# A change to a kernel

A Trainium2 kernel in raw Bass. Each change is traced through the code before it is run; then its result is given, and at the end why.

## The inputs

From the reference program:

~~~python
D_MODEL = 1024
BATCH = 1
SEQ = 256
DEPTH = 2
GRID_W = 64
CTX_LEN = 256
N_BRANCH = 3
BRANCH_W = 1024
Q_BLOCK = 128
EPS = 1e-6
ROPE_BASE = 10000.0
NEG_INF = -1e30
MLA_HEADS = 8
MLA_NOPE = 64
MLA_ROPE = 32
MLA_V = 128
MLA_Q_RANK = 384
MLA_KV_RANK = 256
DIFF_HEADS = 8
DIFF_HD = 64
DIFF_V = 2 * DIFF_HD
SWA_HEADS = 16
SWA_KV_HEADS = 4
SWA_GROUP = SWA_HEADS // SWA_KV_HEADS
SWA_HD = 64
WINDOW = 128
IN_SPLITS = (MLA_Q_RANK, MLA_KV_RANK, MLA_ROPE,
             DIFF_HEADS * 2 * DIFF_HD, DIFF_HEADS * 2 * DIFF_HD, DIFF_HEADS * DIFF_V,
             SWA_HEADS * SWA_HD, SWA_KV_HEADS * SWA_HD, SWA_KV_HEADS * SWA_HD,
             N_BRANCH * BRANCH_W, N_BRANCH * D_MODEL)
D_IN = sum(IN_SPLITS)
DEPTH_2 = 4
N_MIXERS = 3
CHUNK = 128
A_WIDTH = 2 * D_MODEL
A_GROUPS = 8
A_GROUP_DIM = A_WIDTH // A_GROUPS
HEAD_DIM = 128
B_HEADS = D_MODEL // HEAD_DIM
B_PATTERNS = ((128, 1), (512, 4), (2048, 16))
N_B_GROUPS = len(B_PATTERNS)
B_WIDTH = B_HEADS * HEAD_DIM
def setup_inputs(seed=0):
    out = dict(first_inputs(seed))
    for name, value in second_inputs(seed + 1).items():
        if name != "x":
            out[name + "_2"] = value
    return out
def setup_inputs(seed=0):
    import zlib
    import numpy as np
    out = dict(_drawn_inputs(seed))
    spreads = {}
    factors = {'b_mod': 3.304,
     'norm_g': 3.666,
     'mla_q_norm': 8.0,
     'mla_kv_norm': 8.0,
     'diff_subln': 6.383,
     'swa_sink': 8.0,
     'b_q_gain_2': 5.345,
     'b_k_gain_2': 6.35}
    for name, (base, spread) in spreads.items():
        noise = np.random.default_rng([zlib.crc32(name.encode()), seed]).standard_normal(out[name].shape)
        drawn = base * np.exp(spread * noise) if base else spread * noise
        out[name] = __import__('jax').numpy.asarray(drawn.astype(out[name].dtype))
    for name, factor in factors.items():
        out[name] = (out[name] * factor).astype(out[name].dtype)
    return out
~~~

## The kernel

This version passes the check below. Parts that the changes do not touch are left out, as marked.

~~~python
import math
from contextlib import ExitStack
import concourse.bass as bass
import numpy as np
from concourse import mybir
F32 = mybir.dt.float32
F32R = mybir.dt.float32r
ALU = mybir.AluOpType
ACT = mybir.ActivationFunctionType
AX_X = mybir.AxisListType.X
P = 128
D = 1024
KD = D // P
CTX_TILES = (0, 1)
LAT_TILES = (2, 3)
ALL_TILES = CTX_TILES + LAT_TILES
EPS = 1e-6
NEG = -1e30
QR, KVR, ROT, NOPE, MV, MH = 384, 256, 32, 64, 128, 8
MQ = NOPE + ROT
# ... lines 21 to 29 left out
PART_SLOTS = 4
# ... lines 31 to 58 left out
        self.nc, self.ctx, self.known = nc, ctx, known
        self.sems, self.count, self.seen = {}, {}, {}
# ... lines 61 to 64 left out
    def up(self, name, key=None):
        self.count[name] = self.count.get(name, 0) + 1
        self.seen[name, key] = (name, self.count[name])
        return self.sem(name), 1
    def same(self, name, key, other):
        self.seen[name, key] = (other, self.count[other])
    def emptying(self, name, key, job):
        self.seen[name, key] = ("emptied", job)
    def at(self, name, key=None):
        if not self.known:
            return self.sem(name), 1
        other, value = self.known[name, key]
        if other == "emptied":
            return self.emptied(value)
        return self.sem(other), value
# ... lines 80 to 85 left out
    def filled(self, key):
        b, n = self.bank(key)
        return self.sem(f"bank{b}_filled"), n
    def emptied(self, key):
        b, n = self.bank(key)
        return self.sem(f"bank{b}_emptied"), n
    def empties(self, key):
        return self.sem(f"bank{self.bank(key)[0]}_emptied"), 1
class Unit:
    def __init__(self, kind, key, tiles, left, src, rows, col, width, **more):
        self.kind, self.key, self.tiles, self.left, self.width = kind, key, tiles, left, width
        kt = rows // P
        self.chunks = [(src, k, min(KT, kt - k), col, width) for k in range(0, kt, KT)]
        self.kt = kt
        self.more = more
        self.at = []
        self.riders = []
        self.pfirst = self.plast = None
def plan():
    steps, chunks, to_split = [], [], []
    def modulation_unit(l, j):
        return Unit("mod", ("mod", l, j), (0,), ("cond",), ("w_mod", l), D, 512 * j, 512)
    def gemm(*args, **more):
        return place(Unit(*args, **more))
# ... lines 110 to 127 left out
    def with_turn(before):
        n = max(n for n, step in enumerate(steps) if step[0] == "gemm")
        steps[n] = ("gemm", steps[n][1], before)
    steps.append(("condition",))
    steps.append(("norm", 0, ALL_TILES))
    for l in (0, 1):
        qt = ALL_TILES if l == 0 else LAT_TILES
# ... lines 135 to 153 left out
        steps.append(("mla_norm", l, "kv", ALL_TILES))
        steps.append(("turn_c", l, "kv", ALL_TILES))
# ... lines 156 to 171 stand in the diff
        gemm("z", ("z", l, 0, 0), qt, ("h", l), w_in, D, OFF_Z, 512, j=0, l=l, r=0, head=(l, 0, qt))
# ... lines 173 to 192 left out
        pend = []
        for name, col, tiles in (("dq", OFF_DQ, qt), ("dk", OFF_DK, ALL_TILES)):
            for j in range(2):
                pend.append(gemm("rope", (name, l, j), tiles, ("h", l), w_in, D, col + 512 * j, 512, j=j, name=name))
# ... lines 197 to 212 left out
        pend = [gemm("swa_k", ("sk", l), ALL_TILES, ("h", l), w_in, D, OFF_SKV, SKV, name="sk")]
# ... lines 214 to 229 left out
        kind, j = i % 3, i // 3
# ... lines 231 to 304 left out
def key_tiles(t):
    return CTX_TILES if t in CTX_TILES else ALL_TILES
# ... lines 307 to 314 stand in the diff
    with ctx:
        S = Signals(nc, ctx, known)
        steps, chunks, to_split = plan()
        units = [s[1] for s in steps if s[0] == "gemm"]
        top = [(nc.sbuf_base + 63) // 64 * 64]
        def place(name, shape, dt=F32, at=None):
            size = 4 * int(np.prod(shape[1:]))
            where = top[0] if at is None else at
            if at is None:
                top[0] += (size + 31) // 32 * 32
            return nc.alloc_sbuf_tensor_at(name, shape, dt, offset=where)
        X_AT = top[0]
        X = place("x", [P, 4, D])
        H_AT = top[0]
        HH = place("h_high", [P, KD, 512], F32R)
# ... lines 330 to 332 left out
        WH = place("w_high_part", [P, PART_SLOTS, KT, 512], F32R)
        WL = place("w_low_part", [P, PART_SLOTS, KT, 512], F32R)
        MORE = place("w_raw_more", [P, 2 * PART_SLOTS, KT, 512], at=WH_AT)
        STG = place("stage", [P, 3072])
# ... lines 337 to 353 stand in the diff
        V = place("v", [P, 4, D], at=R + 2 * K16)
# ... lines 355 to 361 left out
        MC = place("mla_c", [P, 4, QR + KVR + ROT], at=R + 3 * K16 + 20480)
        CH = place("c_high", [P, 5, 512], F32R, at=R + 3 * K16)
        CL = place("c_low", [P, 5, 512], F32R, at=R + 3 * K16 + 10240)
        XN = place("x_normed", [P, 4, D], at=R + 3 * K16)
# ... lines 366 to 388 left out
        XC = place("c_x", [P, 2, 2048], at=R)
        YC = place("c_y", [P, 2, 2048], at=R + K16)
        MT = place("c_pool_matrix", [P, 4, 384], at=R + 4 * K16)
        IDENT = place("ident", [P, P])
        ONES = place("ones", [P, P])
        CSH = place("rope_hd", [P, 2, 2, 64])
        CSM = place("rope_mla", [P, 2, 2, 32])
# ... lines 396 to 400 left out
        COND = place("cond", [P, KD, 2])
        SIGC = place("cond_sigmoid", [P, KD, 2])
# ... lines 403 to 411 stand in the diff
# ... lines 412 to 419 left out
        STAT = place("stats", [P, 3, 32])
# ... lines 421 to 424 left out
        banks = [ctx.enter_context(nc.psum_tensor(f"bank{b}", [P, 512], F32)) for b in range(8)]
# ... lines 426 to 430 left out
        def stage(n):
            return STG[:, 512 * (n % 4):512 * (n % 4) + 512]
# ... lines 433 to 439 left out
        def ps(key):
            return banks[S.bank(key)[0]]
        def q_low(l, r, h, n, t):
# ... lines 443 to 448 stand in the diff
            if l == 0:
# ... lines 450 to 456 stand in the diff
# ... lines 457 to 459 left out
        part_of = {c: n for n, c in enumerate(to_split)}
        summed = {sums.at[m] for u in units for _, sums, m in u.riders}
        first = len(FIRST_LANDING)
        landed_in = list(FIRST_LANDING) + [(c - first) % RAW_SLOTS for c in range(first, len(chunks))]
        def landed_before(c):
# ... lines 465 to 473 stand in the diff
# ... lines 474 to 502 left out
        def left_ready(left, k, t=None):
# ... lines 504 to 526 left out
        def halves(a):
            return a.rearrange("p (a c) -> p a c", a=2)
        def squares(t):
            return QT[:, :, P * t:P * t + P]
# ... lines 531 to 537 stand in the diff
                return KH[:, 0:4, cols], k_low(l, 2, 0, 4, cols), None
# ... lines 539 to 543 left out
        def chunk_src(c):
            (src, k, kt, col, width) = chunks[c]
            w = dram[src[0]]
            for i in src[1:]:
                w = w[i]
            return w[P * k:P * (k + kt), col:col + width].rearrange("(k p) n -> p k n", p=P)
# ... lines 550 to 552 left out
        def _(sp):
            def rows(name, src, at, count, which):
                sp.dma_start(ROWS[at:at + count, which, :], src).then_inc(S.sem("cond_landed"), 16)
            def weights(c):
                before = landed_before(c)
                if before is not None:
                    sp.wait_ge(*S.at("w_low" if before in part_of else "mod_added" if before in summed else "w_used",
# ... lines 560 to 566 stand in the diff
            for t in ALL_TILES:
                x = dram["ctx"] if t in CTX_TILES else dram["x"]
                sp.dma_start(X[:, t, :], x[0, P * (t % 2):P * (t % 2) + P, :]).then_inc(S.sem(f"x{t}_landed"), 16)
# ... lines 570 to 577 left out
        def _(pool):
# ... lines 579 to 583 left out
            def mix_maps(l, qt):
# ... lines 585 to 590 left out
                for n, (t, h) in enumerate(todo):
# ... lines 592 to 594 left out
                        weight(n + 1, *todo[n + 1])
# ... lines 596 to 601 stand in the diff
                        hs = slice(8 * g, 8 * g + 8)
# ... lines 603 to 623 left out
            rows("b_k", dram["b_k_gain_2"].rearrange("l g p -> (l g) p"), VEC2["b_k"], 3, 1)
            pool.wait_ge(*S.at("w_low", to_split[1]))
            for n in range(2):
                load(CSM[:, n, :, :], dram["k_rope_mla"][n].rearrange("(t p) f -> p t f", p=P), "rope_mla_landed")
            pool.wait_ge(*S.at("w_low", to_split[9]))
            for n in range(2):
                load(CSH[:, n, :, :], dram["k_rope_hd"][n].rearrange("(t p) f -> p t f", p=P), "tables_landed")
                load(CSB[:, n, :, :], dram["k_rope_b"][n].rearrange("(t p) f -> p t f", p=P), "tables_landed")
            for l in range(2):
# ... lines 633 to 638 stand in the diff
            load(acc_spill, ACC[:, :, :].rearrange("p t d -> p (t d)"), "acc_saved")
            mix_maps(0, ALL_TILES)
            for m in range(2):
                pool.wait_ge(*S.filled(("s", 0, 1, ALL_TILES[-1], DH - 1, m)))
# ... lines 643 to 646 left out
            for h in (SH - 2, SH - 1):
                pool.wait_ge(*S.filled(("s", 0, 2, ALL_TILES[-1], h, 0)))
# ... lines 649 to 654 stand in the diff
            for h in (SH - 2, SH - 1):
# ... lines 656 to 677 left out
            pool.wait_ge(S.sem("small_landed"), 16 * 10)
            pool.wait_ge(S.sem("tables_landed"), 16 * 4)
        @block.tensor
        def _(pe):
# ... lines 682 to 687 left out
            def take(pool, key):
                b = POOL[pool][turns[pool] % len(POOL[pool])]
                turns[pool] += 1
                if uses[b]:
                    pe.wait_ge(*S.nth(f"bank{b}_emptied", uses[b]))
                uses[b] += 1
                S.use_bank(key, b, uses[b])
                return b
            def fills(b):
                return S.up(f"bank{b}_filled")
            def once(event):
                sem, value = event
                if (str(sem), value) not in waited:
                    waited.add((str(sem), value))
                    pe.wait_ge(sem, value)
            def turn_late(n, pieces):
                for piece in pieces:
                    late.append((n, piece))
# ... lines 706 to 732 left out
            def gemm(u, turned):
# ... lines 734 to 737 left out
                if u.kind == "mod":
# ... lines 739 to 747 left out
                    if j == 3:
# ... lines 749 to 754 stand in the diff
                    if u.more.get("head") and n == 1:
# ... lines 756 to 771 left out
                    for t in u.tiles:
# ... lines 773 to 784 left out
                        if n == len(u.chunks) - 1:
                            mm.then_inc(*fills(b))
                            if t == u.tiles[-1]:
                                S.same("w_used", c, f"bank{b}_filled")
                        elif t == u.tiles[-1]:
# ... lines 790 to 795 stand in the diff
                raw, landed = landing(c)
                pe.wait_ge(*landed)
# ... lines 798 to 813 left out
            def turn(key, parts, pool="turn", after=()):
                for event in after:
                    once(S.at(*event))
                b = take(pool, key)
                for src, col in parts:
                    p, m = src.shape
                    mm = pe.transpose(banks[b][0:m, col:col + p], src, IDENT[0:p, 0:p])
                mm.then_inc(*fills(b))
# ... lines 822 to 825 left out
            def condition():
                pe.wait_ge(S.sem("cond_landed"), 32)
                pe.wait_ge(S.sem("ident_landed"), 16)
                turn("cond", [(ROWS[0:2 * KD, 2, :], 0)])
                for _ in range(WARM_UP):
                    pe.matmul(banks[POOL["wide"][3]][:, 0:P], IDENT[:, :], IDENT[:, :], start=True, stop=True)
            def small():
                pass
            def modulation(l, j):
                if l or j > 3:
# ... lines 836 to 875 left out
            def turn_c(l, part, tiles):
# ... lines 877 to 882 stand in the diff
                    once(S.at("staged", (u.key, t)))
                    st = stage(stage_no[u.key, t])
# ... lines 885 to 898 stand in the diff
                todo = items(l, r, qt)
                width = VALUE[r]
                for i in range(start, stop or len(todo)):
                    if i < len(todo):
                        t, h = todo[i]
                        nk = P * len(key_tiles(t))
# ... lines 905 to 912 stand in the diff
                            hq, hk = (h, h) if r == 1 else (h // 2, h // 4)
                            q_high, k_high = QH[:, hq, P * t:P * t + P], KH[:, hk, 0:nk]
# ... lines 915 to 1103 left out
            def c_pool(q):
# ... lines 1105 to 1107 left out
                for h in range(2):
                    b = take("turn4", ("turn", "pool", 2 * q + h))
                    for n in range(2):
# ... lines 1111 to 1114 left out
                        mm = pe.matmul(o[:, P:256], XC[:, 1, c:c + P], MT[:, q, 256:384], start=False, stop=True)
                    mm.then_inc(*fills(b))
            def store():
                pass
            todo = dict(gemm=gemm, vectors=vectors, condition=condition, modulation=modulation, norm=norm, small=small,
                        turn_h=turn_h, split_h=split_h, turn_h2=turn_h2, mla_norm=mla_norm, turn_c=turn_c,
                        turn_qk=turn_qk,
                        attend_first=attend_first, attend=attend, head_norm=head_norm, turn_y=turn_y,
                        head_squares=head_squares,
# ... lines 1124 to 1130 left out
        def _(act):
# ... lines 1132 to 1141 left out
            def link(ins):
                ins.then_inc(*S.up("scalar_step"))
                act.wait_ge(*S.nth("scalar_step", S.count["scalar_step"]))
# ... lines 1145 to 1198 left out
            def take_out(u, t):
                w = u.width
                for key in ((u.key, t),):
                    src = ps(key)
                    if u.kind == "update":
# ... lines 1204 to 1210 left out
                        if j == 1 and t == u.tiles[-1]:
                            last.then_inc(*S.up("squares", 1 if l == 0 else "final"))
                            prepare(u.plast + PART_SLOTS + 1)
                        continue
                    if u.kind in ("add", "branch", "c_g"):
# ... lines 1216 to 1223 stand in the diff
                        off = u.more["off"]
                        nc.scalar.copy(MC[:, t, off:off + w], src[:, 0:w]).then_inc(*S.empties(key))
                    elif u.kind == "mla_q":
                        st = stage(stage_no[key])
                        nc.scalar.copy(st[:, 0:w], src[:, 0:w]).then_inc(*S.empties(key))
# ... lines 1229 to 1243 stand in the diff
                    elif u.kind == "swa_k":
                        st = stage(stage_no[key]).rearrange("p (g d f) -> p g d f", g=4, d=2)
# ... lines 1246 to 1299 left out
            def vectors():
                for n, (dst, rows) in enumerate(((VCOL, NVEC), (VCOL2, NVEC2))):
                    act.wait_ge(*S.filled(("vec", n)))
                    nc.scalar.copy(dst[:, :], ps(("vec", n))[:, 0:rows]).then_inc(*S.empties(("vec", n)))
            def condition():
                act.wait_ge(*S.filled("cond"))
                nc.scalar.copy(CCOL[:, :], ps("cond")[:, 0:2 * KD])
                src = ps("cond")[:, 0:2 * KD].rearrange("p (s k) -> p k s", s=2)
                nc.scalar.activation(SIGC[:, :, :], src, ACT.Sigmoid).then_inc(*S.empties("cond"))
            def small():
                act.wait_ge(*S.at("lam_sums"))
                link(nc.scalar.activation(LAMS[:, :, :], LAMS[:, :, :], ACT.Exp))
                S.same("lam_exp", None, "scalar_step")
# ... lines 1313 to 1376 left out
            def high(key, dst, src, scale=None):
                act.wait_ge(*S.filled(key))
                if scale is None:
                    ins = nc.scalar.activation(dst, src, ACT.Copy)
                else:
                    ins = nc.scalar.activation(dst, src, ACT.Identity, scale=scale)
                ins.then_inc(*S.up("turned_high", key))
# ... lines 1384 to 1408 left out
            def turn_c(l, part, tiles):
                if part == "kv":
                    prepare(by_key[("qc", l)].plast + 2)
                for k in C_PIECES[part]:
# ... lines 1413 to 1418 stand in the diff
# ... lines 1419 to 1600 left out
            def store():
                pass
            by_key = {u.key: u for u in units}
            todo = dict(gemm=gemm, vectors=vectors, condition=condition, modulation=modulation, norm=norm, small=small,
                        turn_h=turn_h, split_h=split_h, turn_h2=turn_h2, mla_norm=mla_norm, turn_c=turn_c,
                        turn_qk=turn_qk,
                        attend_first=attend_first, attend=attend, head_norm=head_norm, turn_y=turn_y,
                        head_squares=head_squares,
# ... lines 1609 to 1615 left out
        def _(dve):
# ... lines 1617 to 1622 left out
            def link(ins):
                ins.then_inc(*S.up("vector_step"))
                dve.wait_ge(*S.nth("vector_step", S.count["vector_step"]))
# ... lines 1626 to 1665 left out
            def low(key, dst, src, hi, scale=None):
                dve.wait_ge(*S.at("turned_high", key))
                if scale is None:
                    ins = v.tensor_tensor(dst, src, hi.bitcast(F32), ALU.subtract)
                else:
                    ins = v.scalar_tensor_tensor(out=dst, in0=src, scalar=scale, in1=hi.bitcast(F32),
                                                 op0=ALU.mult, op1=ALU.subtract)
                ins.then_inc(*S.empties(key))
            def rope(dst, src, n, width, cos, sin, after_last_read=None):
                half = width // 2
                tmp = RT[:, 0:n * width].rearrange("p (n f) -> p n f", n=n)
                cosb = cos.unsqueeze(1).to_broadcast([P, n, width])
                sa = sin[:, 0:half].unsqueeze(1).to_broadcast([P, n, half])
                sb_ = sin[:, half:width].unsqueeze(1).to_broadcast([P, n, half])
                v.tensor_tensor(tmp[:, :, 0:half], src[:, :, half:width], sa, ALU.mult)
                v.tensor_tensor(tmp[:, :, half:width], src[:, :, 0:half], sb_, ALU.mult)
                ins = v.tensor_tensor(dst, src, cosb, ALU.mult)
                if after_last_read is None:
                    link(ins)
                else:
                    ins.then_inc(*S.empties(after_last_read))
                    dve.wait_ge(*S.emptied(after_last_read))
                return v.tensor_tensor(dst, dst, tmp, ALU.add)
# ... lines 1689 to 1705 left out
            def take_out(u, t):
                for key in ((u.key, t),):
                    src = ps(key)
# ... lines 1709 to 1718 stand in the diff
                        view = lambda a: a.rearrange("p (h f) -> p h f", h=8)
                        ins = rope(view(stage(stage_no[key])), view(src[:, :]), 8, 64, CSH[:, 0, t - 2, :],
                                   CSH[:, 1, t - 2, :], after_last_read=key)
                        ins.then_inc(*S.up("staged", key))
# ... lines 1723 to 1730 left out
                        v.tensor_copy(st[:, :, 1, :], st[:, :, 0, :]).then_inc(*S.up("staged", key))
# ... lines 1732 to 1824 left out
                    elif kind == "c_g":
                        dve.wait_ge(*S.filled(key))
                        dve.wait_ge(*S.emptied((("cz", j), t)))
# ... lines 1828 to 1838 stand in the diff
                v.tensor_tensor(turned[:, :, half:width], x[:, :, 0:half], sb_, ALU.mult)
                link(v.tensor_tensor(scaled, x, cos.unsqueeze(1).to_broadcast([P, n, width]), ALU.mult))
                v.tensor_tensor(x, turned, scaled, ALU.add).then_inc(*S.up("staged", key))
                dve.wait_ge(*S.at("staged", key))
# ... lines 1843 to 1849 left out
            def condition():
# ... lines 1851 to 1854 left out
                for half in range(2):
                    ins = v.tensor_tensor(SEL[:, half, :], IDENT[:, 32 * half:32 * half + 2],
                                          IDENT[:, 64 + 32 * half:66 + 32 * half], ALU.add)
                ins.then_inc(*S.up("selection"))
                dve.wait_ge(*S.emptied("cond"))
                src = CCOL[:, :].rearrange("p (s k) -> p k s", s=2)
                v.tensor_tensor(COND[:, :, :], src, SIGC[:, :, :], ALU.mult).then_inc(*S.up("cond"))
            def small():
                dve.wait_ge(S.sem("small_landed"), 16 * 10)
                dve.wait_ge(S.sem("tables_landed"), 16 * 4)
                link(v.tensor_tensor(LAMP[:, :, :, :], LAMV[:, :, 0::2, :], LAMV[:, :, 1::2, :], ALU.mult))
                v.tensor_reduce(LAMS[:, :, :], LAMP[:, :, :, :], AX_X, ALU.add).then_inc(*S.up("lam_sums"))
                dve.wait_ge(*S.at("lam_exp"))
                for l in range(2):
                    lam_init = 0.8 - 0.6 * math.exp(-0.3 * l)
                    link(v.tensor_tensor(NLAM[:, l:l + 1], LAMS[:, l, 1:2], LAMS[:, l, 0:1], ALU.subtract))
                    link(v.tensor_scalar(NLAM[:, l:l + 1], NLAM[:, l:l + 1], -lam_init, None, ALU.add))
                    c = VEC["subln"] + l
                    link(v.tensor_scalar(VCOL[:, c:c + 1], VCOL[:, c:c + 1], 1.0 - lam_init, None, ALU.mult))
                link(v.tensor_scalar(NSINK[:, :, :], SINK[:, :, :], -1.0, None, ALU.mult))
                S.same("small_ready", None, "vector_step")
# ... lines 1876 to 1975 left out
            def turn_h2(i, half):
                if not half:
                    prepare(by_key[last_unit[i]].pfirst + 2 + PART_SLOTS)
                for k in (4 * half, 4 * half + 2):
                    key = ("turn", "h2", i, k // 2)
                    dve.wait_ge(*S.at("turned_high", key))
                    for q in range(2):
                        col = VEC["gain2"] + KD * i + k + q
                        ins = v.scalar_tensor_tensor(out=HL[:, k + q, 0:256], in0=ps(key)[:, 256 * q:256 * q + 256],
# ... lines 1985 to 1989 left out
            def mla_norm(l, part, tiles):
# ... lines 1991 to 1999 left out
                ins.then_inc(*S.up("c_normed", (l, part)))
                if part == "q":
# ... lines 2002 to 2013 stand in the diff
                for k in C_PIECES[part]:
                    key = ("turn", "c", l, k)
# ... lines 2016 to 2032 stand in the diff
                    j = u.more["j"]
# ... lines 2034 to 2290 left out
                        WIDEH[:, k:k + 2, :])
            def store():
                pass
            todo = dict(gemm=gemm, vectors=vectors, condition=condition, modulation=modulation, norm=norm, small=small,
                        turn_h=turn_h, split_h=split_h, turn_h2=turn_h2, mla_norm=mla_norm, turn_c=turn_c,
                        turn_qk=turn_qk,
                        attend_first=attend_first, attend=attend, head_norm=head_norm, turn_y=turn_y,
                        head_squares=head_squares,
# ... lines 2299 to 2309 left out
        cos, sin = np.cos(ang).astype(f), np.sin(ang).astype(f)
# ... lines 2311 to 2356 left out
~~~

## The check

Each version is built for the chip and then run in the instruction-level simulator with its race detector on. The run must end, and the outputs must be finite and agree with the reference within bounds. A version can fail by a data race, a semaphore race, a deadlock, NaN or inf, wrong values, a read of memory that it has not written, or a refusal by the build. The simulator fills memory that was never written with NaN and refuses most reads of bytes that still belong to an earlier tile.

## Change 1, to the kernel above

~~~diff
--- before.py
+++ after.py
@@ -156,16 +156,16 @@
         gemm("mla_c", ("qc", l), qt, ("h", l), w_in, D, OFF_QC, QR, off=0)
         pend = []
         for j in range(4):
-            pend.append(gemm("mla_kv", ("ukv", l, j), ALL_TILES, ("ckv", l), ("mla_w_ukv", l), KVR, 384 * j, 384, j=j))
-            if len(pend) > 1:
-                with_turn(pend.pop(0))
+            gemm("mla_kv", ("ukv", l, j), ("keys", "ctx", "lat"), ("ckv", l), ("mla_w_ukv", l), KVR, 384 * j, 384,
+                 j=j, l=l)
             if j == 0:
                 steps.append(("mla_norm", l, "q", qt))
             if j == 2:
                 steps.append(("turn_c", l, "q", qt))
         for j in range(2):
             pend.append(gemm("mla_q", ("uq", l, j), qt, ("c", l), ("mla_w_uq", l), QR, 384 * j, 384, j=j))
-            with_turn(pend.pop(0))
+            if j:
+                with_turn(pend.pop(0))
         steps.append(("attend_first", l, 0, qt))
         if l == 0:
             steps.append(("small",))
@@ -307,8 +307,6 @@
 def qk_parts(u):
     if u.kind == "mla_q":
         return MQ, 4
-    if u.kind == "mla_kv":
-        return MQ, 2
     return P, 4
 def program(nc, dram, out, known):
     ctx = ExitStack()
@@ -337,17 +335,19 @@
         PTS = place("probs_turned", [P, 1536])
         MODROW = PTS[:, 1024:1280]
         RT = place("rope_tmp", [P, 512])
+        ROT_TMP = place("rope_mla_tmp", [P, 2 * 4 * ROT])
+        Q_PARTS = place("q_parts", [P, 2, 2, P], F32R, at=top[0] - 4 * (512 + 2 * 4 * ROT))
         R = top[0]
         K16 = 16384
         top[0] += 5 * K16
         QT = place("q_turned", [P, 8, 512], at=R)
-        KTT = place("k_turned", [P, 8, 512], at=R + K16)
         QH = place("q_high", [P, 8, 512], F32R, at=R)
         KH = place("k_high", [P, 8, 512], F32R, at=R + K16)
         QL_ACC = place("q_low_by_acc", [P, 8, 512], F32R, at=R + 4 * K16)
         QL_X = place("q_low_by_x", [P, 8, 512], F32R, at=X_AT)
         QL_LAT = place("q_low_lat", [P, 8, 256], F32R, at=X_AT)
         KL_X = place("k_low_by_x", [P, 8, 512], F32R, at=X_AT)
+        KL_Q = place("k_low_by_q", [P, 16, 256], F32R, at=R)
         KL_Y = place("k_low_by_y", [P, 4, 512], F32R, at=R + 3 * K16)
         KL_ACC = place("k_low_by_acc", [P, 4, 512], F32R, at=R + 4 * K16)
         KL_K = place("k_low_by_k", [P, 4, 512], F32R, at=R + K16 + K16 // 2)
@@ -403,9 +403,8 @@
         UNUSED = place("table_results", [P, 32])
         MODV = place("mod_cols", [P, 2, 24, 2])
         HA = place("h_scale", [P, 2, KD, 2])
-        KR = place("k_rot", [P, 4, ROT])
-        LAMV = place("lam_rows", [P, 2, 4, 64], at=X_AT)
-        LAMP = place("lam_products", [P, 2, 2, 64], at=X_AT + 2048)
+        LAMV = place("lam_rows", [P, 2, 4, 64], at=R + 4 * K16)
+        LAMP = place("lam_products", [P, 2, 2, 64], at=R + 4 * K16 + 2048)
         LAMS = place("lam_sums", [P, 2, 2])
         NLAM = place("neg_lam", [P, 2])
         SINK = place("sink", [P, 2, SH])
@@ -443,6 +442,10 @@
             if l:
                 return QL_LAT[:, h:h + n, P * (t - 2):P * (t - 2) + P]
             return (QL_ACC if r == 1 else QL_X)[:, h:h + n, P * t:P * t + P]
+        def mla_k_low(l, h, rows, nk):
+            if l and h > 3:
+                return KL_Q[rows, 4 * (h - 4):4 * (h - 4) + 4:2, :]
+            return KL_X[rows, h, 0:nk]
         def k_low(l, r, h, n, cols):
             if r == 2:
                 return KL_K[:, h:h + n, cols]
@@ -450,7 +453,7 @@
                 return KL_X[:, h:h + n, cols]
             return KL_Y[:, h:h + n, cols] if h < 4 else KL_ACC[:, h - 4:h - 4 + n, cols]
         staged = [(s[1], t) for s in steps if s[0] == "gemm" and s[1].kind in
-                  ("mla_q", "mla_kv", "rope", "swa_k", "b_qk") for t in s[1].tiles]
+                  ("mla_q", "rope", "swa_k", "b_qk") for t in s[1].tiles]
         stage_no = {(u.key, t): n for n, (u, t) in enumerate(staged)}
         busy = [step for step in steps if step[0] not in ("modulation", "small")]
         before_norm = {before[1].key for before, step in zip(busy, busy[1:]) if before[0] == "gemm" and
@@ -465,9 +468,11 @@
             same = [b for b in range(max(0, c - first), c) if landed_in[b] == landed_in[c]]
             return same[-1] if same else None
         last_in_part = [max(c for c in range(first) if landed_in[c] == RAW_SLOTS + n) for n in range(2 * PART_SLOTS)]
+        def parts_of(c):
+            return 2 * chunks[c][2] if chunks[c][0][0] == "mla_w_ukv" else 1
         def landing(c):
             n = landed_in[c]
-            times = landed_in[:c + 1].count(n)
+            times = sum(parts_of(b) for b in range(c + 1) if landed_in[b] == n)
             if n < RAW_SLOTS:
                 return RAW[:, n], (S.sem(f"w_landed{n}"), 16 * times)
             return MORE[:, n - RAW_SLOTS], (S.sem(f"more_landed{n - RAW_SLOTS}"), 16 * times)
@@ -531,7 +536,7 @@
         def items(l, r, qt):
             return [(t, h) for t in qt for h in range(HEADS[r])]
         def by_vector(u, n):
-            return u.kind in ("b_qk", "mla_kv") or (n % 2 == 1 and u.kind == "mla_q")
+            return u.kind == "b_qk" or (n % 2 == 1 and u.kind == "mla_q")
         def parted(u, t):
             l, cols = u.key[1], slice(P * t, P * t + P)
             if u.kind == "swa_k":
@@ -560,7 +565,14 @@
                                      before))
                 _, _, kt, _, width = chunks[c]
                 raw, (landed, _) = landing(c)
-                sp.dma_start(raw[:, 0:kt, 0:width], chunk_src(c)).then_inc(landed, 16)
+                if parts_of(c) == 1:
+                    sp.dma_start(raw[:, 0:kt, 0:width], chunk_src(c)).then_inc(landed, 16)
+                    return
+                src = chunk_src(c).rearrange("p k (h f) -> p k h f", h=2)
+                for a, b, at in ((0, NOPE, 0), (NOPE, NOPE + MV, 2 * NOPE)):
+                    for k in range(kt):
+                        dst = raw[:, k, at:at + 2 * (b - a)].rearrange("p (h f) -> p h f", h=2)
+                        sp.dma_start(dst, src[:, k, :, a:b]).then_inc(landed, 16)
             rows("c_ctx", dram["c_ctx"].rearrange("(k p) -> k p", p=P), 0, KD, 2)
             rows("c", dram["c"].rearrange("a (k p) -> (a k) p", p=P), KD, KD, 2)
             sp.dma_start(IDENT[:, :], dram["k_ident"]).then_inc(S.sem("ident_landed"), 16)
@@ -596,6 +608,29 @@
                     pool.wait_ge(*S.at("map_scaled", (l, t, h)))
                     nc.gpsimd.tensor_tensor(p0, p0, p1, ALU.add).then_inc(*S.up("maps_mixed", (l, t, h)))
                     S.same("probs", (l, 1, t, h), "maps_mixed")
+            def spread_rotated(l):
+                rows = slice(NOPE, MQ)
+                pool.wait_ge(*S.at("rot_split", l))
+                nc.gpsimd.tensor_copy(KH[rows, 1:8, :], KH[rows, 0:1, :].bitcast(F32).to_broadcast([ROT, 7, 512]))
+                for h in range(1, MH):
+                    low = mla_k_low(l, h, rows, 512)
+                    src = KL_X[rows, 0, :].bitcast(F32)
+                    if l and h > 3:
+                        src = src.rearrange("p (a c) -> p a c", a=2)
+                    ins = nc.gpsimd.tensor_copy(low, src)
+                ins.then_inc(*S.up("rot_spread", l))
+            def part_queries(l, qt):
+                todo = items(l, 0, qt)
+                pool.wait_ge(*S.at("c_normed", (l, "q")))
+                for i, (t, h) in enumerate(todo):
+                    q = QT[0:MQ, h, P * t:P * t + P]
+                    high, low = Q_PARTS[0:MQ, i % 2, 0, :], Q_PARTS[0:MQ, i % 2, 1, :]
+                    pool.wait_ge(*S.emptied(("turn", ("uq", l, h // 4), t)))
+                    if i >= 2:
+                        pool.wait_ge(*S.filled(("s", l, 0, *todo[i - 2], 0)))
+                    nc.gpsimd.tensor_copy(high, q).then_inc(*S.up("q_high", (l, i)))
+                    pool.wait_ge(*S.at("q_high", (l, i)))
+                    nc.gpsimd.tensor_tensor(low, q, high.bitcast(F32), ALU.subtract).then_inc(*S.up("q_parted", (l, i)))
             def sliding(l, qt):
                 for t in qt:
                     for g in range(2):
@@ -633,6 +668,8 @@
                 for n, name in enumerate(("diff_lq1", "diff_lk1", "diff_lq2", "diff_lk2")):
                     load(LAMV[:, l, n, :], dram[name][l:l + 1, :].to_broadcast([P, 64]), "small_landed")
                 load(SINK[:, l, :], dram["swa_sink"][l:l + 1, :].to_broadcast([P, SH]), "small_landed")
+            spread_rotated(0)
+            part_queries(0, ALL_TILES)
             for t in ALL_TILES:
                 for j in range(2):
                     pool.wait_ge(*S.emptied((("t", 0, 0, j), t)))
@@ -649,6 +686,8 @@
             for t in ALL_TILES:
                 x = dram["ctx"] if t in CTX_TILES else dram["x"]
                 load(X[:, t, :], x[0, P * (t % 2):P * (t % 2) + P, :], f"x{t}_back")
+            spread_rotated(1)
+            part_queries(1, LAT_TILES)
             mix_maps(1, LAT_TILES)
             load_window(1, LAT_TILES)
             sliding(1, LAT_TILES)
@@ -749,6 +788,9 @@
                         for k in (4, 5):
                             turn(*h_piece(0, k, "turn"))
                     return
+                if u.kind == "mla_kv":
+                    keys_and_values(u)
+                    return
                 for n, (src, k0, kt, col, width) in enumerate(u.chunks):
                     while late and late[0][0] <= n:
                         turn(*late.pop(0)[1])
@@ -790,6 +832,34 @@
                             mm.then_inc(*S.up("w_used", c))
                 if turned and not turns_inside(u):
                     turn_qk(turned)
+            def keys_and_values(u):
+                while late:
+                    turn(*late.pop(0)[1])
+                c = u.at[0]
+                pe.wait_ge(*S.at("w_low", c))
+                slot = part_of[c] % PART_SLOTS
+                keys, values = slice(0, 2 * NOPE), slice(2 * NOPE, u.width)
+                for k in range(u.kt):
+                    once(left_ready(u.left, k))
+                b = take("wide", (u.key, "keys"))
+                for k in range(u.kt):
+                    wh, wl = WH[:, slot, k, keys], WL[:, slot, k, keys]
+                    pe.matmul(banks[b][:, :], wh, CH[:, 3 + k, :], start=(k == 0), stop=False)
+                    pe.matmul(banks[b][:, :], wh, CL[:, 3 + k, :], start=False, stop=False)
+                    mm = pe.matmul(banks[b][:, :], wl, CH[:, 3 + k, :], start=False, stop=(k == u.kt - 1))
+                mm.then_inc(*fills(b))
+                for side, tiles in (("ctx", CTX_TILES), ("lat", LAT_TILES)):
+                    b = take("wide", (u.key, side))
+                    for t in tiles:
+                        o = banks[b][:, 256 * (t % 2):256 * (t % 2) + 256]
+                        for k in range(u.kt):
+                            high, low = left_high_low(u.left, k, t)
+                            wh, wl = WH[:, slot, k, values], WL[:, slot, k, values]
+                            pe.matmul(o, high, wh, start=(k == 0), stop=False)
+                            pe.matmul(o, high, wl, start=False, stop=False)
+                            mm = pe.matmul(o, low, wh, start=False, stop=(k == u.kt - 1))
+                    mm.then_inc(*fills(b))
+                S.same("w_used", c, f"bank{b}_filled")
             def ride(u, n, pool="out"):
                 c = u.at[n]
                 k0 = u.chunks[n][1]
@@ -877,6 +947,10 @@
                 turn_late(3 if part == "kv" else 0,
                           [(("turn", "c", l, k), [(MC[:, t, P * k:P * k + P], P * t) for t in tiles], "turn4",
                             [("c_normed", (l, part))]) for k in C_PIECES[part]])
+                if part == "kv":
+                    rot = slice(QR + KVR - NOPE, QR + KVR + ROT)
+                    turn_late(3, [(("turn", "rot", l), [(MC[:, t, rot], P * t) for t in tiles], "turn4",
+                                   [("k_rot", l)])])
             def turn_qk(u):
                 width, pieces = qk_parts(u)
                 for t in u.tiles:
@@ -885,14 +959,22 @@
                     turn(("turn", u.key, t), [(st[:, width * n:width * n + width], P * n) for n in range(pieces)],
                          "turn4")
             def qk_ready(l, r, t, h):
-                q, k = {0: (("uq", l, h // 4), ("ukv", l, h // 2)), 1: (("dq", l, h // 4), ("dk", l, h // 4)),
+                if r == 0:
+                    once(S.at("q_parted", (l, items(l, 0, ALL_TILES if l == 0 else LAT_TILES).index((t, h)))))
+                    once(S.at("k_parted", (l, h // 2)))
+                    once(S.at("rot_spread", l))
+                    return
+                q, k = {1: (("dq", l, h // 4), ("dk", l, h // 4)),
                         2: (("sq", l, h // 8), ("sk", l))}[r]
                 once(S.emptied(("turn", q, t)))
                 for kt in key_tiles(t):
                     once(S.emptied(("turn", k, kt)))
             def values_ready(l, r, t, h):
                 for kt in key_tiles(t):
-                    once(S.emptied(({0: ("ukv", l, h // 2), 1: ("dv", l, h // 4), 2: ("sv", l)}[r], kt)))
+                    if r == 0:
+                        once(S.emptied((("ukv", l, h // 2), "ctx" if kt in CTX_TILES else "lat")))
+                        continue
+                    once(S.emptied(({1: ("dv", l, h // 4), 2: ("sv", l)}[r], kt)))
             def attend_first(l, r, qt):
                 pass
             def attend(l, r, qt, start=FIRST, stop=None):
@@ -905,8 +987,11 @@
                         qk_ready(l, r, t, h)
                         if r == 0:
                             b = take("turn4" if i < FIRST else "wide", ("s", l, r, t, h, 0))
-                            pe.matmul(banks[b][:, 0:nk], QT[0:MQ, h, P * t:P * t + P], KTT[0:MQ, h, 0:nk],
-                                      start=True, stop=True).then_inc(*fills(b))
+                            high, low = Q_PARTS[0:MQ, i % 2, 0, :], Q_PARTS[0:MQ, i % 2, 1, :]
+                            k_high, kl = KH[0:MQ, h, 0:nk], mla_k_low(l, h, slice(0, MQ), nk)
+                            pe.matmul(banks[b][:, 0:nk], high, k_high, start=True, stop=False)
+                            pe.matmul(banks[b][:, 0:nk], low, k_high, start=False, stop=False)
+                            pe.matmul(banks[b][:, 0:nk], high, kl, start=False, stop=True).then_inc(*fills(b))
                         elif r == 1 or h % 2 == 0:
                             halves = [(h, 0), (h, 1)] if r == 1 else [(h, 0), (h + 1, 0)]
                             two = [take("turn4" if i < FIRST else "wide", ("s", l, r, t, hh, m)) for hh, m in halves]
@@ -1216,8 +1301,9 @@
                         continue
                     if u.kind in ("rope", "swa_k") and t in LAT_TILES:
                         continue
-                    if u.kind == "mla_q" or u.kind == "mla_kv" or u.kind == "b_qk" or \
-                            u.kind in ("rope", "swa_k"):
+                    if u.kind in ("mla_q", "b_qk", "rope", "swa_k") or t == "lat":
+                        if t == "lat":
+                            continue
                         stage_free(act, key)
                     act.wait_ge(*S.filled(key))
                     if u.kind == "mla_c":
@@ -1229,15 +1315,15 @@
                         if t in CTX_TILES:
                             S.emptying("staged", key, key)
                     elif u.kind == "mla_kv":
-                        st = stage(stage_no[key])[:, 0:2 * MQ].rearrange("p (h f) -> p h f", h=2)
-                        kv = src[:, 0:w].rearrange("p (h f) -> p h f", h=2)
                         j = u.more["j"]
-                        act.wait_ge(*S.at("k_rot", u.key[1]))
-                        nc.scalar.copy(V[:, t, 256 * j:256 * j + 256].rearrange("p (h f) -> p h f", h=2),
-                                       kv[:, :, NOPE:NOPE + MV])
-                        nc.scalar.copy(st[:, :, NOPE:MQ], KR[:, t:t + 1, :].to_broadcast([P, 2, ROT]))
-                        nc.scalar.copy(st[:, :, 0:NOPE], kv[:, :, 0:NOPE]).then_inc(*S.empties(key))
-                        S.emptying("staged", key, key)
+                        if t == "keys":
+                            for m in range(2):
+                                last = nc.scalar.activation(KH[0:NOPE, 2 * j + m, :], src[NOPE * m:NOPE * m + NOPE, :],
+                                                            ACT.Copy)
+                            last.then_inc(*S.up("turned_high", key))
+                            continue
+                        nc.scalar.copy(V[:, 0:2, 256 * j:256 * j + 256],
+                                       src.rearrange("p (t f) -> p t f", t=2)).then_inc(*S.empties(key))
                     elif u.kind == "rope":
                         nc.scalar.copy(stage(stage_no[key]), src[:, :]).then_inc(*S.empties(key))
                         S.emptying("staged", key, key)
@@ -1413,6 +1499,8 @@
                     key = ("turn", "c", l, k)
                     col = VEC["q_norm"] + 3 * l + k if k < 3 else VEC["kv_norm"] + 2 * l + k - 3
                     high(key, CH[:, k, P * tiles[0]:512], ps(key)[:, P * tiles[0]:512], scale=VCOL[:, col:col + 1])
+                if part == "kv":
+                    high(("turn", "rot", l), KH[NOPE:MQ, 0, :], ps(("turn", "rot", l))[NOPE:MQ, :])
             def turn_qk(u):
                 for n in range(len(u.tiles)):
                     turn_piece(u, n)
@@ -1709,10 +1797,27 @@
                     kind = u.kind
                     j = u.more.get("j")
                     cols = slice(512 * j, 512 * j + 512) if j is not None else None
-                    if kind == "mla_q" and t in LAT_TILES:
+                    if kind == "mla_kv":
+                        if t == "keys":
+                            l = u.more["l"]
+                            dve.wait_ge(*S.at("turned_high", key))
+                            for m in range(2):
+                                h = 2 * j + m
+                                lo = mla_k_low(l, h, slice(0, NOPE), 512)
+                                hi, k_all = KH[0:NOPE, h, :], src[NOPE * m:NOPE * m + NOPE, :]
+                                if l and h > 3:
+                                    hi, k_all = halves(hi), halves(k_all)
+                                ins = v.tensor_tensor(lo, k_all, hi.bitcast(F32), ALU.subtract)
+                            ins.then_inc(*S.empties(key))
+                            S.emptying("k_parted", (l, j), key)
+                        elif t == "lat":
+                            dve.wait_ge(*S.filled(key))
+                            v.tensor_copy(V[:, 2:4, 256 * j:256 * j + 256],
+                                          src.rearrange("p (t f) -> p t f", t=2)).then_inc(*S.empties(key))
+                    elif kind == "mla_q" and t in LAT_TILES:
                         st = stage(stage_no[key])[:, 0:4 * MQ].rearrange("p (h f) -> p h f", h=4)[:, :, NOPE:MQ]
                         dve.wait_ge(*S.emptied(key))
-                        rope_in_place(st, 4, ROT, CSM[:, 0, t - 2, :], CSM[:, 1, t - 2, :], key)
+                        rope_in_place(st, 4, ROT, CSM[:, 0, t - 2, :], CSM[:, 1, t - 2, :], key, ROT_TMP)
                     elif kind == "rope" and t in LAT_TILES:
                         stage_free(dve, key)
                         dve.wait_ge(*S.filled(key))
@@ -1828,11 +1933,11 @@
                         y = YC[:, t - 2, cols]
                         v.tensor_tensor(y, y, src[:, :], ALU.mult).then_inc(*S.empties(key))
                         S.emptying("wide_gated", (2, t, j), key)
-            def rope_in_place(x, n, width, cos, sin, key):
+            def rope_in_place(x, n, width, cos, sin, key, tmp=RT):
                 half = width // 2
                 size = n * width
-                turned = RT[:, 0:size].rearrange("p (n f) -> p n f", n=n)
-                scaled = RT[:, size:2 * size].rearrange("p (n f) -> p n f", n=n)
+                turned = tmp[:, 0:size].rearrange("p (n f) -> p n f", n=n)
+                scaled = tmp[:, size:2 * size].rearrange("p (n f) -> p n f", n=n)
                 sa = sin[:, 0:half].unsqueeze(1).to_broadcast([P, n, half])
                 sb_ = sin[:, half:width].unsqueeze(1).to_broadcast([P, n, half])
                 v.tensor_tensor(turned[:, :, 0:half], x[:, :, half:width], sa, ALU.mult)
@@ -2002,12 +2107,10 @@
                     return
                 if l == 0:
                     dve.wait_ge(S.sem("rope_mla_landed"), 32)
-                for t in CTX_TILES:
-                    v.tensor_copy(KR[:, t, :], MC[:, t, QR + KVR:])
                 for t in LAT_TILES:
                     x = MC[:, t:t + 1, QR + KVR:]
-                    link(rope(KR[:, t:t + 1, :], x, 1, ROT, CSM[:, 0, t - 2, :], CSM[:, 1, t - 2, :]))
-                S.same("k_rot", l, "vector_step")
+                    rope_in_place(x, 1, ROT, CSM[:, 0, t - 2, :], CSM[:, 1, t - 2, :], ("rot", l, t), ROT_TMP)
+                S.same("k_rot", l, "staged")
             def turn_c(l, part, tiles):
                 if part == "kv":
                     prepare(by_key[("qc", l)].plast + 2)
@@ -2016,17 +2119,14 @@
                     a = P * tiles[0]
                     col = VEC["q_norm"] + 3 * l + k if k < 3 else VEC["kv_norm"] + 2 * l + k - 3
                     low(key, CL[:, k, a:512], ps(key)[:, a:512], CH[:, k, a:512], scale=VCOL[:, col:col + 1])
+                if part == "kv":
+                    key = ("turn", "rot", l)
+                    low(key, KL_X[NOPE:MQ, 0, :], ps(key)[NOPE:MQ, :], KH[NOPE:MQ, 0, :])
+                    S.emptying("rot_split", l, key)
             def turn_qk(u):
                 for n in range(len(u.tiles)):
                     turn_piece(u, n)
             def turn_piece(u, n):
-                if u.kind == "mla_kv":
-                    for t in u.tiles[n:n + 1]:
-                        key = ("turn", u.key, t)
-                        j = u.more["j"]
-                        dve.wait_ge(*S.filled(key))
-                        v.tensor_copy(KTT[0:MQ, 2 * j:2 * j + 2, P * t:P * t + P],
-                                      ps(key)[0:MQ, 0:2 * P].rearrange("p (n c) -> p n c", n=2)).then_inc(*S.empties(key))
                 if u.kind == "mla_q" and n < len(u.tiles) and by_vector(u, n):
                     t = u.tiles[n]
                     key = ("turn", u.key, t)
~~~

### Trace

1. The diff in order.
- `plan`: `mla_kv` units take parts ("keys","ctx","lat"). They leave `pend`, and `with_turn` runs only at `uq` j=1.
- `qk_parts` loses its `mla_kv` case.
- Placement: adds `ROT_TMP`, `Q_PARTS` and `KL_Q`, drops `KTT`.
- `KR` goes; `LAMV` and `LAMP` move from `X_AT` to `R + 4*K16`.
- `mla_k_low` is added; `staged` loses `mla_kv`; `parts_of` feeds the `landing` counts; `by_vector` changes.
- SP splits a `ukv` chunk into 2*kt DMAs.
- Pool gains `spread_rotated` and `part_queries`, called once per layer.
- PE gains `keys_and_values`, the "rot" turn, new ready waits and a three-matmul score.
- ScalarE fills `KH` and the context half of `V`. VectorE fills low keys and the latent half of `V`.
- `rope_in_place` takes `tmp`; `k_rot` becomes a "staged" event; `turn_c` splits "rot"; the `KTT` copy goes.

2. Landing counts. A `ukv` chunk has kt = 256/128 = 2, so `parts_of` gives 4. SP issues 2 column ranges x 2 k = 4 DMAs, each adding 16, so 64. `landing` sums 4 for it and 1 for any other chunk of the slot, then multiplies by 16. The wait is for the full total, which the Trainium skill's DMA page requires. Destination columns are 0..127 for keys and 128..383 for values: 384, the unit's width. The counts agree.

3. Does `Q_PARTS` collide with anything? Its size is 2*2*128*4 = 2048 bytes. Its start is top - 4*(512+256) = top - 3072, the start of `RT`, and it ends where `ROT_TMP` begins. So it shares exactly `RT`. The remaining MLA ropes now use `ROT_TMP`. Pool first waits on `c_normed` (l,"q"), a VectorE increment, which covers earlier VectorE use of `RT`. The `dq` rope waits for a bank filled by a later gemm; its placement against the last MLA scores lies partly in omitted lines. Within the loop, item i=2 reuses buffer 0 after `filled(("s", l, 0, *todo[0], 0))`, and the last item waits on the score two before it. The printed lines show no clash here.

4. Does `KL_Q` damage the queries in layer 1? For h=4 the indices are 0 and 2, flat columns 0..255 and 512..767 of `QT`, which are the context columns of heads 0 and 1. For h=7 they are 12 and 14, heads 6 and 7. Layer 1 queries use columns 256..511 of each head. These are disjoint. Heads 0..3 use `KL_X` bytes 0..8191, the X tiles 0 and 1. The latent X tiles at 8192..16383 stay untouched.

5. In layer 0 `KL_X` takes all 16384 bytes at `X_AT`. That explains why `LAMV` had to leave it. X is loaded again later under `x{t}_back`. The next question is what lives at the new place of `LAMV`.

6. Bytes relative to R, with K16 = 16384:
- `CH` = 49152..59391.
- `CL` starts at 49152 + 10240 = 59392, has 5*512*4 = 10240 bytes, and ends at 69632.
- `LAMV` starts at 65536, has 2*4*64*4 = 2048 bytes, and ends at 67584.
- `LAMP` = 67584..68607.
Inside `CL`, 65536 is offset 6144 = 3*2048. So `LAMV` is exactly `CL[:, 3, :]`, the low part of the first kv piece, and `LAMP` is half of `CL[:, 4, :]`.

7. Who uses `CL[:, 3, :]` in layer 0? VectorE writes it in `turn_c(0,"kv")`: `low(key, CL[:, k, a:512], ...)` for k=3. PE reads it in `keys_and_values` for j=0..3: `CL[:, 3 + k, :]` in the keys part, and again as the low left operand of the values.

8. When is `LAMV` written? Pool issues `load(LAMV[:, l, n, :], ...)` eight times. The last gate before them is `pool.wait_ge(*S.at("w_low", to_split[9]))`, followed by the table loads, which the queue does not wait for. No line between that wait and `for l in range(2)` tests a read of `CL`.

9. Does `w_low` of `to_split[9]` come after those reads? `turn_late(3, ...)` needs a unit with chunk index 3 for D=1024, which suggests KT=2. Then, with no other split units ahead, kv holds 0..3, qc 4..7, `ukv` 8..11. Index 9 is the weight of `ukv` j=1. VectorE's `turn_c` for "kv" calls `prepare(by_key[("qc", l)].plast + 2)`, and 7+2 = 9. That stands before the `low` lines writing `CL`. Splitting weight 9 needs only slot 9 % 4 = 1 released by weight 5, a qc chunk. So the increment can precede both the write of `CL[:, 3, :]` and all four units' reads.

10. If KT were 4, index 9 would be `uq` j=1 and its slot would wait for index 5, `ukv` j=1. Reads by j=2 and j=3 would still be unordered with the load. Other split units placed ahead would only make the gate earlier. Either reading leaves the DMA unordered with PE reads of the same bytes.

11. Does another wait close it? `small_landed` is waited on only in `small`, after `attend_first`, and at the end of Pool's stream. PE does not wait on it before `ukv`, and the loads do not wait on PE's `ukv` reads. Before the change these bytes lay at `X_AT`, outside `CL`. Engines synchronize only through semaphores, as the skill's architecture overview states.

12. `LAMP` is written by VectorE in `small`. By then the PE banks of `ukv` and `uq` feed VectorE work, so it is not the first fault.

13. Remaining places. `spread_rotated` touches partitions 64..95 in SBUF only, legal for Pool. It waits on `rot_split`, the emptying of the "rot" bank by the VectorE subtract, which itself waited on ScalarE's `turned_high`. `KH[NOPE:MQ]` is 32 rows from partition 64, matching the bank rows since the turned slice starts at 384+256-64 = 576 and is 96 wide. PE waits on `rot_spread`, `q_parted` and `k_parted` before a score. Two 256-column groups in a value bank run one after the other, so no open sum is cleared.

14. The layer 0 loads of `LAMV` onto `CL[:, 3, :]` rank first. They are unordered with the VectorE write and the PE reads on every schedule the printed waits allow, so a detector should report them whatever the timing. Wrong keys or wrong lambda would only follow behind that. The forecast is a data race between Pool's DMA loads and the low kv operand.

Verdict before the run: it fails with a data race (chance of passing: 6 in 100).

### Result

The version failed with a data race.

~~~text
RaceCondition: Single-core race (core 0)
WRITE(lam_rows_121) without proper synchronization with prior op READ(c_low_79) which is PE instruction #347, but this WRITE is only synchronized with PE instructions through #321. The current op is SDMA packets on SWDGE queue 0 (qPoolDynamic) engines 0,1,2,3,4,5,6,7,8,9,10,11,12,13,14,15 (#17 on engine 0).
Prior Instruction I-2341 :  PE Matmult out=[dt.float32@bank2_set:[[512, 128], [1, 512]]] in=[dt.float32r@c_low_79_set+1536:[[2560, 128], [1, 512]], dt.float32r@w_high_part_53_set:[[4096, 128], [1, 128]]] start_tensor_calc=False stop_tensor_calc=False tile_size=(128, 128) tile_position=(0, 0) 
Current Instruction I-1371 :  PL DMACopy out=[dt.float32@lam_rows_121_set:[[512, 128], [1, 64]]] in=[dt.float32@in_diff_lq1_dram_set:[[0, 128], [1, 64]]] queue=qPoolDynamic mode=Copy oob_is_err=True cce_op=AluOpType.bypass single_packet=False ant_dge_precooked=False  update:S[small_landed]+=16
~~~

## Trying a fix

Step 6 found this fault. `lam_rows_121` is `LAMV`, loaded by Pool I-1371; `c_low_79` at +1536 is `CL[:, 3, :]`, read by PE #347 (I-2341). Pool's waits cover PE only through #321. The loads need the last layer 0 `ukv` fill; `small_landed` then guards `LAMP` too.

~~~diff
--- before.py
+++ after.py
@@ -665,4 +665,5 @@
                 load(CSH[:, n, :, :], dram["k_rope_hd"][n].rearrange("(t p) f -> p t f", p=P), "tables_landed")
                 load(CSB[:, n, :, :], dram["k_rope_b"][n].rearrange("(t p) f -> p t f", p=P), "tables_landed")
+            pool.wait_ge(*S.filled((("ukv", 0, 3), "lat")))
             for l in range(2):
                 for n, name in enumerate(("diff_lq1", "diff_lk1", "diff_lq2", "diff_lk2")):
~~~

The last `ukv` fill follows every PE read of `CL[:, 3:5]` in layer 0, and PE waited for VectorE's low writes before those reads. Pool's later `spread_rotated` and `part_queries` serve only scores, which come after `ukv`, so the printed order shows no waiting cycle. No count or space total changes. The risks are a second race hidden by the first, such as `KL_X` over `X`, or a user of the region at `R + 4 * K16` in left-out lines. Chance of passing: 70 in 100.

The patched version failed with a data race.

~~~text
RaceCondition: Serialization hazard (Pool instruction with Q7 core 4 writing SBUF partitions 64-79 then Pool instruction with Q7 core 0 writing SBUF partitions 64-79): the earlier instruction is Pool instruction #5 and engine Pool is only synchronized with Pool instructions through #4 when the current instruction issues; two Q7 cores both reading, or both writing, the same 16 SBUF partitions at the same time can corrupt data and hang the Pool engine (seen on trn2 hardware). Make the Pool engine wait for the earlier instruction's completion before it issues the current one.
Earlier instruction:
I-1351 :  PL Memset out=[dt.float32@ones_108_set:[[128, 128], [1, 128]]] mode=Const constant=1065353216  update:S[ones]++1
Current instruction:
[cut]
~~~

### A second try, on top of the first

The first race is gone, and one that it hid shows. Earlier Pool #5 (I-1351) is the `ones_108` memset, with Q7 core 4 on partitions 64-79; Pool is synchronized only through #4. The current instruction is cut, but core 0 on 64-79 fits an operand that starts at 64, as in `spread_rotated`: `slice(NOPE, MQ)`, added by the change. `part_queries` starts at 0, so it repeats the slip behind the spread, and layer 1 likely has it there too. A repair can put a Pool completion wait before and after each spread. The first `q_high` copy is already followed by one, so the spread can go there, with a wait for `rot_spread` behind it. No scratch tile or event from a left-out line is needed.

~~~diff
--- before.py
+++ after.py
@@ -631,4 +631,7 @@
                     nc.gpsimd.tensor_copy(high, q).then_inc(*S.up("q_high", (l, i)))
                     pool.wait_ge(*S.at("q_high", (l, i)))
+                    if i == 0:
+                        spread_rotated(l)
+                        pool.wait_ge(*S.at("rot_spread", l))
                     nc.gpsimd.tensor_tensor(low, q, high.bitcast(F32), ALU.subtract).then_inc(*S.up("q_parted", (l, i)))
             def sliding(l, qt):
@@ -670,5 +673,4 @@
                     load(LAMV[:, l, n, :], dram[name][l:l + 1, :].to_broadcast([P, 64]), "small_landed")
                 load(SINK[:, l, :], dram["swa_sink"][l:l + 1, :].to_broadcast([P, SH]), "small_landed")
-            spread_rotated(0)
             part_queries(0, ALL_TILES)
             for t in ALL_TILES:
@@ -688,5 +690,4 @@
                 x = dram["ctx"] if t in CTX_TILES else dram["x"]
                 load(X[:, t, :], x[0, P * (t % 2):P * (t % 2) + P, :], f"x{t}_back")
-            spread_rotated(1)
             part_queries(1, LAT_TILES)
             mix_maps(1, LAT_TILES)
~~~

The wait on `q_high` for item 0 covers every earlier Pool compute instruction, and the wait on `rot_spread` covers the copies from partition 64 before the next one from 0. The spread copies among themselves share one start partition. Scores alone need `rot_spread`, and they already follow the `uq` turns that item 0 waits for, so no cycle appears. Space and counts stay the same. A later race over `RT`, `KL_X` or `KL_Q` may still be hidden. Chance of passing: 66 in 100.

The patched version passed the check.

The run passed with both waits in place, in the simulator only; it was not run on a chip. The patch cures both faults. It gives up overlap of the lambda and sink loads with the `ukv` units, and of the spread with the first `uq` turn. The gate is there for the `LAMV` loads; the `SINK` loads could be issued before it.

## Why change 1 failed

The first fault is decided by the Trainium skill's architecture overview: engines synchronize only through semaphores. Before the change `LAMV` lay at `X_AT`, outside `CL`, so no order with the kv matmuls was needed.

The second fault follows another rule, printed in the message: two Q7 cores both reading, or both writing, the same 16 SBUF partitions at the same time can corrupt data; the skill's GPSIMD page says that consecutive Pool instructions are no barrier between Q7 cores. The cores are counted from the start partition of the operand, 16 partitions each. In an instruction that starts at 0, partitions 64 to 95 belong to cores 4 and 5. In one that starts at 64 they belong to cores 0 and 1. `spread_rotated` brought the Pool copies that start at `NOPE`, and with them that need. The message's current instruction is cut, so that it is one of these copies is inferred from its core 0 on partitions 64 to 79; the passing run agrees.

A chip has the same missing order for the first fault: lambda rows could land in the low kv operand before PE has read it. Actual damage there was not run.

The trace in hindsight. The forecast of the first fault was right. Steps 6 to 8 decided it: the byte overlap, the PE readers and the early gate.

Steps 9 and 14 most likely go too far about VectorE. Step 9 rested on left-out lines for KT = 2, for the chunk order and for whether `prepare(9)` includes weight 9. The message's 4096 settles KT, since it is 4*KT*512, so step 10's KT = 4 branch drops out. Slot 0 fits the numbering of `ukv` j=0 as 8.

Step 14 calls the loads unordered with the VectorE write as well. The message does not name that, and its counts speak against it. The last qc chunk has 4 tiles x 2 k x 3 = 24 matmuls. If #347 is the second keys matmul, that chunk is #322 to #345, and #321 is likely the "rot" turn issued before it. A gate that covers that turn most likely comes from a split done after the `high` and `low` lines of `turn_c`. VectorE's write of `CL[:, 3, :]` is then ordered before the load. This is inferred, since `prepare` is left out. The PE reads remain unordered, which is the reported fault.

Step 13 found the new Pool copies legal and checked their producer, but did not compare their start partition with that of the Pool instructions around them. That missed the second fault, which the first one hid. The patched version has a completion wait on each side of the spread.

To carry over. When a change moves a DMA-filled buffer to a new offset, add up the byte range against every buffer sharing it, and check that the load's wait follows the last read of the overlapped slice. When it adds Pool instructions that start at another partition, compare which Q7 core serves each 16 partitions there and in the Pool instructions around them. Where the cores differ on shared partitions, check for a completion wait between the two.
